# A change to a kernel

A Trainium2 kernel in raw Bass. Each change is traced through the code before it is run; then its result is given, and at the end why.

## The inputs

From the reference program:

~~~python
D_MODEL = 2048
BATCH = 1
SEQ = 256
DEPTH = 1
D_MIX = D_MODEL
CONV_W = D_MIX // 2
CONV_GROUPS = 16
GLA_HEADS = 4
GLA_DV = D_MIX - CONV_W
HEAD_V = GLA_DV // GLA_HEADS
GLA_DK = GLA_DV // 2
HEAD_K = GLA_DK // GLA_HEADS
GATE_RANK = 16
GATE_TAU = 16
CHUNK = 64
CONV_K = 3
D_FF = 5632
EPS = 1e-6
D_IN = 3 * CONV_W + 2 * GLA_DK + 2 * GLA_DV + GATE_RANK
POOL_WIDTH = D_MODEL // 2
POOL_WINDOWS = (2, 4, 8, 16)
POOL_GROUPS = len(POOL_WINDOWS)
POOL_GROUP_DIM = POOL_WIDTH // POOL_GROUPS
SB_HEAD_DIM = 128
SB_HEADS = (D_MODEL // 2) // SB_HEAD_DIM
SB_WIDTH = SB_HEADS * SB_HEAD_DIM
N_BRANCHES = 2
IN_WIDTH = POOL_WIDTH + 3 * SB_WIDTH + N_BRANCHES * D_MODEL
D_FF_2 = 4 * D_MODEL
Q_BLOCK = 128
N_MOD = 6
_drawn_inputs = setup_inputs
def setup_inputs(seed=0):
    out = dict(first_inputs(seed))
    for name, value in second_inputs(seed + 1).items():
        if name != "x":
            out[name + "_2"] = value
    return out
def setup_inputs(seed=0):
    import zlib
    import numpy as np
    out = dict(_drawn_inputs(seed))
    spreads = {}
    factors = {'b_mod': 3.36,
     'mix_post_w': 3.42,
     'gate_b': 8.0,
     'gla_norm_w': 7.634,
     'ffn_pre_w': 2.916,
     'ffn_post_w': 3.796,
     'norm1_w_2': 5.67,
     'q_norm_w_2': 8.0,
     'k_norm_w_2': 8.0,
     'pool_scale_2': 3.938,
     'norm2_w_2': 8.0}
    for name, (base, spread) in spreads.items():
        noise = np.random.default_rng([zlib.crc32(name.encode()), seed]).standard_normal(out[name].shape)
        drawn = base * np.exp(spread * noise) if base else spread * noise
        out[name] = __import__('jax').numpy.asarray(drawn.astype(out[name].dtype))
    for name, factor in factors.items():
        out[name] = (out[name] * factor).astype(out[name].dtype)
    return out
~~~

## The kernel

This version passes the check below. Parts that the changes do not touch are left out, as marked.

~~~python
from contextlib import ExitStack
from dataclasses import dataclass
import concourse.bass as bass
from concourse import mybir
F32 = mybir.dt.float32
F32R = mybir.dt.float32r
BF16 = mybir.dt.bfloat16
U8 = mybir.dt.uint8
ALU = mybir.AluOpType
ACT = mybir.ActivationFunctionType
EPS = 1e-6
T = 256
NRAW = 4
NUNIT = 4
# ... lines 15 to 62 left out
JOBS = [j for js in STAGES for j in js]
INDEX = {id(j): n for n, j in enumerate(JOBS)}
# ... lines 65 to 68 left out
BANK_OF, USE_OF = {}, {}
# ... lines 70 to 72 left out
        BANK_OF[_n], USE_OF[_n] = _count % NBANK, _count // NBANK
# ... lines 74 to 76 left out
LOADS, UNITS, UNITS_OF = [], [], []
# ... lines 78 to 82 left out
def loads_of(jobs):
    out = []
    for j in jobs:
        n, k, units = INDEX[id(j)], 0, []
# ... lines 87 to 114 left out
SLOTS = [ls for ls in QKV]
AT_ALR = len(SLOTS)
# ... lines 117 to 119 left out
AT_NORM1 = len(SLOTS)
SLOTS += slots_of(O_UP, L_FFN) + [[]]
AT_NORM2 = len(SLOTS)
# ... lines 123 to 126 left out
AT_NORM3 = len(SLOTS)
SLOTS += slots_of(O_FF1, L_FF2) + [[]] * DRAIN
NSLOT = len(SLOTS)
# ... lines 130 to 186 left out
SPLITS = [[] for _ in range(NSLOT)]
# ... lines 188 to 205 left out
def build(nc, A, out):
    with ExitStack() as ctx:
        def sb(name, shape, dt=F32, on=ctx):
            return on.enter_context(nc.sbuf_tensor(name, shape, dt))
        def ps(name, shape):
            return ctx.enter_context(nc.psum_tensor(name, shape, F32))
        def sem(name):
            return ctx.enter_context(nc.semaphore(name))
        V, S, PE, G, SP = nc.vector, nc.scalar, nc.tensor, nc.gpsimd, nc.sync
        X = sb("X", [128, 16, T])
        H = sb("H", [128, 16, 2 * T], F32R)
        raw = sb("raw", [128, NRAW, 2048])
        WH = sb("WH", [128, NUNIT, 1024], F32R)
        WL = sb("WL", [128, NUNIT, 1024], F32R)
        cols = sb("cols", [128, NCOLS])
        mods = sb("mods", [128, 2, 96])
        eff = sb("eff", [128, 64])
        cb = sb("cb", [128, 2048])
        mean = sb("mean", [128, 128])
        neg_low = sb("neg_low", [128, 128])
        strict = sb("strict", [128, 128])
        masks = sb("masks", [128, 8, 128], U8)
# ... lines 228 to 234 stand in the diff
        with ExitStack() as front:
            raw2 = sb("raw2", [128, NRAW, 2048], on=front)
        with ExitStack() as mix:
            Y = sb("Y", [128, 16, 2 * T], F32R, mix)
            Q1 = sb("Q1", [128, 4, T], on=mix)
            K1 = sb("K1", [128, 4, T], on=mix)
            PF = sb("PF", [128, 2, 4, T], on=mix)
            QK = sb("QK", [128, 8, T], on=mix)
            VN = sb("VN", [128, 2, 1024], on=mix)
            D = sb("D", [128, 8, 128], on=mix)
# ... lines 245 to 254 left out
        with ExitStack() as mix2:
            M = sb("M", [128, 16, T], on=mix2)
            YAB = sb("YAB", [128, 8, 2 * T], F32R, mix2)
            gt = sb("gt", [128, 4, T], on=mix2)
# ... lines 259 to 273 left out
        zero = eps[:, 2:3].bitcast(BF16)[:, 0:1]
        pre_bias = eff[:, 48:64]
        xr = [QK[:, k, :] for k in range(8)] + [VN[:, k // 4, k % 4 * T:(k % 4 + 1) * T] for k in range(8)]
        ALR = D[0:RANK, 0:2, :].rearrange("p a n -> p (a n)")
        w2 = OFF[0:16, :, :].rearrange("p a n -> p (a n)")
        Pf, Ff = PF[:, 0, :, :], PF[:, 1, :, :]
        QS, KS = QK[:, 0:4, :], QK[:, 4:8, :]
        oT = PF[:, :, :, :].rearrange("p a h t -> p (a h) t")
        vn = VN[:, :, :].rearrange("p a n -> p (a n)")
# ... lines 283 to 289 stand in the diff
        y_out = [QK[:, j, :] for j in range(8)] + [PF[:, j // 4, j % 4, :] for j in range(8)]
        wp = AT[:, 0:2048].rearrange("p (g c e) -> p g c e", g=4, c=2)
        invc = AT[:, 2048:3072].rearrange("p (g t) -> p g t", g=4)
        mean_r, neg_low_r, neg_one_r = exact[:, 0, :], exact[:, 1, :], exact[:, 2, :]
        U2, W2 = M[:, 0:8, :], M[:, 8:16, :]
        Z2d = VN2[:, :, :].rearrange("p a (b t) -> p (a b) t", t=T)
        at4 = AT[:, :].rearrange("p (b h k) -> p b h k", b=4, h=2)
        AL, AN, AB = at4[:, 0, :, :], at4[:, 1, :, :], at4[:, 2, :, :]
        at4r = ATr[:, :].rearrange("p (b h k) -> p b h k", b=4, h=2)
# ... lines 299 to 306 stand in the diff
            table, at, *rest = LOADS[l]
            if l in L_ALR:
                w = A[table][at].rearrange("p (k c) -> p k c", k=16)[:, :, 0:RANK]
                return [(raw_of(slot)[:, 0:16 * RANK].rearrange("p (k c) -> p k c", k=16), w)]
            if l in BESIDE:
                w = A[table].rearrange("j p c -> p j c")[:, :, 256 * at:256 * at + 256]
                dst = raw_of(slot).rearrange("p (j c) -> p j c", j=8)
                if l in O_UP:
                    return [(dst[:, 0:4, :], w[:, 0:4, :]), (dst[:, 4:8, :], w[:, 44:48, :])]
                j0 = rest[0] if rest else 0
                return [(dst, w[:, j0:j0 + 8, :])]
            n = sum(len(UNITS[u]) for u in UNITS_OF[l]) * 128
            return [(raw_of(slot)[:, 0:n], A[table][at, rest[0]] if rest else A[table][at])]
        s_c, s_c2, s_cols, s_small, s_w2, s_mask, s_wp, s_store = (
            sem(x) for x in ("s_c", "s_c2", "s_cols", "s_small", "s_w2", "s_mask", "s_wp", "s_store"))
        s_x = [sem(f"s_x{i}") for i in range(4)]
        s_raw = [sem(f"s_raw{i}") for i in range(2 * NRAW)]
        s_hi, s_lo, s_unit = sem("s_hi"), sem("s_lo"), sem("s_unit")
        s_low, s_taken = sem("s_low"), [sem(f"s_taken{i}") for i in range(NBANK)]
        s_cb, s_cact, s_mod, s_eff = sem("s_cb"), sem("s_cact"), sem("s_mod"), sem("s_eff")
        s_const = sem("s_const")
# ... lines 328 to 333 stand in the diff
            sem(x) for x in ("s_gpe", "s_gact", "s_gdve", "s_gq", "s_gfp", "s_gd"))
        s_hpe, s_hact, s_hdve = sem("s_hpe"), sem("s_hact"), sem("s_hdve")
        s_exact = sem("s_exact")
        s_yc, s_yr, s_f, s_ya, s_yb, s_mg, s_f2 = (
            sem(x) for x in ("s_yc", "s_yr", "s_f", "s_ya", "s_yb", "s_mg", "s_f2"))
        s_cv, s_cvh, s_rp, s_rh = (sem(x) for x in ("s_cv", "s_cvh", "s_rp", "s_rh"))
        s_ut, s_uc, s_us, s_up, s_fh = (sem(x) for x in ("s_ut", "s_uc", "s_us", "s_up", "s_fh"))
        s_gas, s_gap, s_gbs, s_mm, s_mh = (sem(x) for x in ("s_gas", "s_gap", "s_gbs", "s_mm", "s_mh"))
        s_f2r, s_f2h, s_xf, s_y2 = (sem(x) for x in ("s_f2r", "s_f2h", "s_xf", "s_y2"))
        s_o, s_ot, s_oc, s_og, s_op, s_oh, s_fo = (
            sem(x) for x in ("s_o", "s_ot", "s_oc", "s_og", "s_op", "s_oh", "s_fo"))
        s_gh, s_f2o = sem("s_gh"), sem("s_f2o")
        s_own_act, s_own_dve = sem("s_own_act"), sem("s_own_dve")
        EFF_GATE_MIX, EFF_A1, EFF_S1, EFF_GATE_FFN, EFF_A2, EFF_S2 = 1, 2, 3, 4, 5, 6
        EFF_GATE1, EFF_A3, EFF_S3, EFF_GATE2 = 7, 8, 9, 10
# ... lines 349 to 363 left out
        def wait_taken(eng, n):
            eng.wait_ge(s_taken[BANK_OF[n]], USE_OF[n] + 1)
        def opening_of(use):
            return [u for l in (O_UP, O_PROJ, O_FF1)[use] for u in UNITS_OF[l]]
# ... lines 368 to 406 left out
        def tensor():
# ... lines 408 to 446 left out
            def run(ls, which):
                for t in range(len(UNITS[UNITS_OF[ls[0]][which]])):
                    for l in ls:
# ... lines 450 to 455 left out
                        mm = run_tile(n, kk, WH[:, u % NUNIT, c], WL[:, u % NUNIT, c])
                        if t == len(UNITS[u]) - 1:
                            mm.then_inc(s_unit, 1)
            def run_beside(l, which):
# ... lines 460 to 469 left out
                for t, (n, _) in enumerate(UNITS[u]):
                    mm = PE.matmul(acc(n), WH[:, u % NUNIT, t * 128:(t + 1) * 128], H[:, k, T:2 * T], start=False,
                                   stop=(k == 15 and t % 2 == 1))
                mm.then_inc(s_unit, 1)
            def run_v(l, which):
# ... lines 475 to 477 left out
                for half in range(2):
                    hi = H[:, k, half * 128:half * 128 + 128]
                    lo = H[:, k, T + half * 128:T + half * 128 + 128]
                    for c in range(2):
# ... lines 482 to 484 left out
                        mm = PE.matmul(PS[half][:, b], lo, WH[:, u % NUNIT, b], start=False, stop=(k == 15))
# ... lines 486 to 490 left out
            def clear(half, again):
                for c in range(2):
                    zeros(PS[half][:, c * 512:(c + 1) * 512])
                for _ in range(again):
                    zeros(PS[half][:, 512:1024], start=False)
            def start_up():
                PE.wait_ge(s_const, 2)
                PE.wait_ge(s_c, 16)
                for c, b in enumerate((PM[2][:, :], PM[3][:, :], PS[1][:, 0:512], PS[1][:, 512:1024])):
                    PE.matmul(b, mean[0:1, :], cb[0:1, c * 512:(c + 1) * 512], start=True, stop=True).then_inc(s_cb, 1)
                zeros(PM[0][:, :])
                zeros(PM[1][:, :])
                PE.wait_ge(s_cact, 1)
                zeros(PM[2][:, :])
                zeros(PM[3][:, :])
                PE.wait_ge(s_sqadd, 3)
# ... lines 507 to 527 stand in the diff
                    wait_taken(PE, N_ALR)
                    PE.wait_ge(s_at, 5)
                    for hd in range(4):
                        mm = PE.matmul(PS[0][:, hd * T:(hd + 1) * T], w2[:, hd * 128:(hd + 1) * 128], ALR, start=True,
                                       stop=True)
                    mm.then_inc(s_gpe, 1)
                elif 24 <= h <= 56 and h % 4 == 0:
                    lev = (h - 24) // 4 - 1
                    Pb = PS[(lev + 1) % 2]
# ... lines 537 to 543 left out
                    for hd in range(4):
                        if lev == 7:
                            mm = PE.matmul(Pb[:, hd * 128:(hd + 1) * 128], KS[:, hd, 0:128], QS[:, hd, 128:256],
                                           start=True, stop=True)
                            continue
                        for b in range(2):
                            t = slice(b * 128, (b + 1) * 128)
                            if lev < 0:
                                mm = PE.matmul(Pb[:, (2 * hd + b) * 128:(2 * hd + b + 1) * 128], K1[:, hd, t],
                                               Q1[:, hd, t], start=True, stop=True)
                            else:
                                mm = PE.matmul(Pb[:, (2 * hd + b) * 64:(2 * hd + b + 1) * 64], KS[:, hd, t],
                                               queries(QS[:, hd, t], lev), start=True, stop=True)
                    mm.then_inc(s_gpe, 1)
                elif h in (58, 59):
# ... lines 559 to 562 left out
                    for hh in range(2):
                        hd = 2 * half + hh
                        for e in range(2):
# ... lines 566 to 570 left out
                            mm = PE.matmul(Pb[:, c0 + 128:c0 + 256], v1, D[:, 2 * hd + 1, :], start=False, stop=True)
                    mm.then_inc(s_gpe, 1)
                elif h == 62:
# ... lines 574 to 576 left out
                    for hd in range(4):
                        mm = PE.matmul(PS[0][:, hd * T:(hd + 1) * T], mean[:, :], qv[:, hd, 0, :], start=True, stop=True)
                    mm.then_inc(s_gpe, 1)
            def heads(h):
                if h in (22, 24):
                    half = (h - 22) // 2
                    PE.wait_ge(s_hdve, 6)
                    PE.wait_ge(s_wp, 32)
                    PE.wait_ge(s_rstd, 5)
                    for gg in range(2):
                        g = 2 * half + gg
                        for e in range(2):
                            for c in range(2):
                                c0 = (2 * gg + e) * T
                                mm = PE.matmul(PS[half][:, c0:c0 + T], wp[:, g, c, e * 128:(e + 1) * 128],
                                               W2[:, 2 * g + c, :], start=(c == 0), stop=(c == 1))
                    mm.then_inc(s_hpe, 1)
                elif h in (34, 50):
                    first = h == 34
                    PE.wait_ge(s_hdve, 8 if first else 10)
# ... lines 597 to 599 left out
                    for half in range(2):
                        for c in range(2):
# ... lines 602 to 604 left out
                            mm = PE.matmul(b, mean_r, ATr[:, t], start=False, stop=True)
                    mm.then_inc(s_hpe, 1)
                for pair, name in pair_steps(h):
                    if name == "scores":
                        if pair == 0:
                            PE.wait_ge(s_hdve, 11)
                            PE.wait_ge(s_hact, 18)
                        else:
                            PE.wait_ge(s_hdve, 11 + 6 * (pair - 1) + 2)
                        for j in range(2):
                            hd = 2 * pair + j
                            PE.matmul(ZP[:, j, 0:256], K2[:, hd, 0:128], Q2[:, hd, :], start=True, stop=True)
                            mm = PE.matmul(ZP[:, j, 256:384], K2[:, hd, 128:256], Q2[:, hd, 128:256],
                                           start=True, stop=True)
                        mm.then_inc(s_hpe, 1)
                    elif name == "later":
                        PE.wait_ge(s_hdve, 11 + 6 * pair + 4)
# ... lines 622 to 634 stand in the diff
                        for j in range(2):
                            hd = 2 * pair + j
                            v0, v1 = VN2[:, 0, hd * 128:(hd + 1) * 128], VN2[:, 1, hd * 128:(hd + 1) * 128]
                            PE.matmul(FP[:, j, 0:128], v0, AB[:, j, 0:128], start=True, stop=True)
                            PE.matmul(FP[:, j, 128:256], v0, AB[:, j, 128:256], start=True, stop=False)
                            mm = PE.matmul(FP[:, j, 128:256], v1, AB[:, j, 256:384], start=False, stop=True)
                        mm.then_inc(s_hpe, 1)
            def side(s, half):
                if AT_ALR <= s < AT_NORM1:
                    gla(2 * (s - AT_ALR + 7) + half)
                elif AT_NORM2 <= s < AT_GB:
                    heads(2 * (s - AT_NORM2 - 1) + half)
            start_up()
            for s, ls in enumerate(SLOTS):
# ... lines 649 to 669 stand in the diff
                elif s == AT_NORM3 + 12:
                    PE.wait_ge(s_gh, 2)
                    for c in range(2):
                        beat(PS[1][:, c * 512:(c + 1) * 512])
                for n in DONE[s]:
                    if USE_OF[n]:
                        PE.wait_ge(s_taken[BANK_OF[n]], USE_OF[n])
                    else:
                        PE.wait_ge(s_at, BANK_OF[n] + 1)
                if s < AT_ALR:
# ... lines 680 to 701 left out
        def scalar():
            own = [0]
            def step(ins):
                ins.then_inc(s_own_act, 1)
                own[0] += 1
                S.wait_ge(s_own_act, own[0])
            def round_unit(u):
# ... lines 709 to 712 left out
                S.copy(part(WH), w).then_inc(s_hi, 1)
            def low_half(n):
                S.wait_ge(s_unit, JOB_ENDS[n])
                if USE_OF[n]:
                    S.wait_ge(s_taken[BANK_OF[n]], USE_OF[n])
# ... lines 718 to 723 stand in the diff
                step(S.activation(dst[:, :], src, ACT.Ln, bias=eps[:, 0:1]))
                S.activation(dst[:, :], dst[:, :], ACT.Exp, scale=-0.5).then_inc(s_rstd, 1)
            def round_h(t, i):
                S.activation(H[:, i, 0:T], t, ACT.Identity, bias=eff[:, 16 + i:17 + i]).then_inc(s_hh, 1)
            def make_h(use):
                units = opening_of(use)
                for i in range(16):
                    S.wait_ge(s_td, 16 * use + i + 1)
                    round_h(tmps[:, i % 4, :], i)
                    if i + 2 < 16:
                        round_unit(units[i + 2])
            def y_squares(use, i, y, g):
                if i >= 2:
                    S.wait_ge(s_yadd, 15 * use + i - 1)
                S.activation(SQ[use][:, i % 2, 0, :], y, ACT.Square).then_inc(s_ysq, 1)
                S.activation(SQ[use][:, i % 2, 2, :], y, ACT.Square, scale=g).then_inc(s_yz, 1)
            def behind(n, lag):
# ... lines 741 to 747 left out
                elif j.kind == "conv":
                    i = j.i % 8
                    U = cv[:, 2 + i % 2, 0:T]
# ... lines 751 to 759 left out
                    elif lag == 3 and j.i < 8:
                        wait_taken(S, n)
                        S.copy(Y[:, i, 0:T], U).then_inc(s_cvh, 1)
                elif j.kind == "r":
                    if lag == 1:
# ... lines 765 to 767 left out
                        S.activation(Q1[:, j.i % 4, :], acc(n), ACT.Silu).then_inc(s_taken[BANK_OF[n]], 1)
                    if lag == (2 if j.i < 7 else 1):
                        S.wait_ge(s_rp, j.i + 1)
                        S.copy(Y[:, 8 + j.i, 0:T], oT[:, j.i, :]).then_inc(s_rh, 1)
                elif j.kind == "out" and lag == 1:
                    S.wait_ge(s_unit, JOB_ENDS[n])
                    if j.i == 0:
# ... lines 775 to 781 stand in the diff
                    i0 = j.i % 44 - 4
                    dst = (ug, uv)[j.i // 44][:, i0 % 2, :]
                    if lag == 2:
                        wait_taken(S, n)
                        if i0 >= 2:
                            S.wait_ge(s_f, i0 - 1)
                        S.activation(dst, ub[:, 2 * (j.i // 44) + i0 % 2, 2:T + 2], ACT.Copy,
                                     scale=col("ffn_conv_w", 3 * j.i + 2)).then_inc(s_ut, 1)
                    elif lag == 3 and j.i < 44:
                        S.wait_ge(s_uc, 2 * i0 + 1)
                        S.activation(dst, dst, ACT.Silu).then_inc(s_us, 1)
                    elif lag == 4 and j.i >= 44:
# ... lines 794 to 796 left out
                        S.copy(FB[j.g % 2][:, (i0 + 4) % 11, 0:T], dst).then_inc(s_fh, 1)
                elif j.kind == "down" and j.g == 3 and lag == (2 if j.i < 14 else 1):
                    wait_taken(S, n)
# ... lines 800 to 806 stand in the diff
                    g = gt[:, j.i % 4 - 1:j.i % 4 + 1, :]
                    S.activation(g, g, ACT.Sigmoid).then_inc(s_gas, 1)
                elif j.kind == "gb" and lag == 2:
                    wait_taken(S, n)
                    S.activation(gt[:, 0, :], gt[:, 0, :], ACT.Sigmoid).then_inc(s_gbs, 1)
                elif j.kind == "bup" and lag == 2:
                    S.wait_ge(s_mm, j.i + 1)
                    S.copy(MG[:, j.i, 0:T], M[:, j.i, :]).then_inc(s_mh, 1)
                elif j.kind == "wo" and lag == 1:
                    wait_taken(S, n)
# ... lines 817 to 823 stand in the diff
                    if j.g >= 2:
                        S.wait_ge(s_unit, JOB_ENDS[FF2_LAST[j.g - 2]])
                    S.copy(FC[j.g % 2][:, j.i % 16, 0:T], gr[:, j.i % 3, :]).then_inc(s_f2h, 1)
            def gla(h):
                if h == 19:
                    S.wait_ge(s_gpe, PE_GATE)
                    for hd in range(4):
                        ins = S.activation(Pf[:, hd, :], PS[0][:, hd * T:(hd + 1) * T], ACT.Identity,
                                           bias=col("gate_b", hd))
                    ins.then_inc(s_gact, 1)
                elif h == 20:
# ... lines 835 to 838 left out
                    S.activation(Ff, Ff, ACT.Ln, bias=1.0).then_inc(s_gact, 1)
# ... lines 840 to 860 left out
                elif h == 63:
                    load_ln()
                    S.wait_ge(s_gpe, PE_NORM)
                    step(S.activation(K1[:, :, :], PS[0][:, :].rearrange("p (a n) -> p a n", n=T), ACT.Ln,
                                      bias=eps[:, 0:1], scale=8.0))
                    S.activation(K1[:, :, :], K1[:, :, :], ACT.Exp, scale=-0.5).then_inc(s_gact, 1)
            def heads(h):
# ... lines 868 to 875 left out
                elif h in (31, 47):
                    first = h == 31
                    src, n0 = (Q2, N_Q2) if first else (K2, N_K2)
# ... lines 879 to 967 left out
            def side(s, half):
                if s < AT_NORM1:
                    gla(2 * (s - AT_ALR + 7) + half)
                elif AT_NORM2 <= s < AT_GB:
                    heads(2 * (s - AT_NORM2 - 1) + half)
            for i in (2, 3):
                S.dma_start(X[:, 4 * i:4 * i + 4, :], A["x"][:, 4 * i:4 * i + 4, :]).then_inc(s_x[i], 16)
            S.dma_start(cols[:, :], A["cols"]).then_inc(s_cols, 16)
            for i, sq in enumerate((Q1[:, :, :], K1[:, :, :], Pf, Ff)):
# ... lines 977 to 979 left out
            for c, b in enumerate((PM[2][:, :], PM[3][:, :], PS[1][:, 0:512], PS[1][:, 512:1024])):
                ins = S.activation(cb[:, c * 512:(c + 1) * 512], b, ACT.Silu, scale=2048.0)
            ins.then_inc(s_cact, 1)
# ... lines 983 to 990 stand in the diff
                    round_unit(UNITS_OF[l][k % 2])
                S.wait_ge(s_mod, MOD_COUNT[0, 16 + k])
                S.activation(eff[:, k:k + 1], mods[:, 0, 16 + k:17 + k], ACT.Identity, bias=pre_bias[:, k:k + 1],
                             scale=col("mix_pre_w", k))
                S.wait_ge(s_mod, MOD_COUNT[0, k])
                step(S.activation(eff[:, 16 + k:17 + k], mods[:, 0, k:k + 1], ACT.Identity, bias=col("b_mod", k)))
# ... lines 997 to 999 left out
                t, a = tmps[:, k % 4, :], eff[:, k:k + 1]
                S.activation(H[:, k, 0:T], xr[k], ACT.Identity, bias=eff[:, 16 + k:17 + k], scale=a)
                S.activation(t, xr[k], ACT.Identity, bias=eff[:, 16 + k:17 + k], scale=a).then_inc(s_hh, 1)
# ... lines 1003 to 1005 left out
            for l, parts in ((QKV[7][0], [(Q1[:, 2 * b:2 * b + 2, :], PM[b], 128.0 ** -0.5) for b in range(2)]
                              + [(K1[:, 2 * b:2 * b + 2, :], PM[2 + b], 1.0) for b in range(2)]),
                             (QKV[7][1], [(VN[:, half, :], PS[half], 1.0) for half in range(2)])):
                S.wait_ge(s_unit, UNIT_ENDS[UNITS_OF[l][1]])
                for dst, b, f in parts:
                    if l == QKV[7][1]:
                        S.copy(dst, b[:, :]).then_inc(s_at, 1)
                    else:
                        S.activation(dst, b[:, :].rearrange("p (j t) -> p j t", j=2), ACT.Copy, scale=f).then_inc(s_at, 1)
            for s in range(AT_ALR, NSLOT):
# ... lines 1016 to 1030 stand in the diff
                    S.wait_ge(s_c2, 16)
                    S.activation(cb[:, :], cb[:, :], ACT.Silu).then_inc(s_cact, 1)
                if s == AT_OUT:
                    results(s)
                for l in SPLITS[s] if s > AT_ALR else []:
                    for u in UNITS_OF[l]:
# ... lines 1037 to 1042 left out
        def vector():
            own = [0]
            def step(ins):
                ins.then_inc(s_own_dve, 1)
                own[0] += 1
                V.wait_ge(s_own_dve, own[0])
            def rest_unit(u):
                _, w, part = unit_src(u)
                V.wait_ge(s_hi, u + 1)
                V.tensor_tensor(part(WL), w, part(WH).bitcast(F32), ALU.subtract).then_inc(s_lo, 1)
# ... lines 1053 to 1059 left out
            def mod_cols(dst, which, tile, wname, plus_one, bias, j=0, n=16):
                V.wait_ge(s_mod, max(MOD_COUNT[which, tile + j + k] for k in range(n)))
                src = mods[:, which, tile + j:tile + j + n]
                ins = V.tensor_tensor(dst, src, col(bias, tile + j, n), ALU.add)
                if plus_one:
                    step(ins)
                    ins = V.tensor_scalar(dst, dst, 1.0, None, ALU.add)
                if wname:
                    step(ins)
                    ins = V.tensor_tensor(dst, dst, col(wname, j, n), ALU.mult)
                ins.then_inc(s_eff, 1)
# ... lines 1071 to 1097 left out
            def behind(n, lag):
                j = JOBS[n]
                if j.kind == "conv":
                    MP, i = cv[:, 1, :], j.i % 8
                    U = cv[:, 2 + i % 2, 0:T]
# ... lines 1103 to 1137 left out
                elif j.kind == "up":
                    b, i0 = j.i // 44, j.i % 44 - 4
                    U, dst = ub[:, 2 * b + i0 % 2, :], (ug, uv)[b][:, i0 % 2, :]
# ... lines 1141 to 1292 left out
            def heads(h):
# ... lines 1294 to 1305 left out
                elif h == 18:
# ... lines 1307 to 1311 left out
                    for g in range(4):
                        src = (W2, Z2d, W2, Z2d)[g]
                        ins = V.tensor_tensor(W2[:, 2 * g:2 * g + 2, :], src[:, 2 * g:2 * g + 2, :],
# ... lines 1315 to 1333 left out
                elif h in (36, 52):
                    first = h == 36
                    src, w = (Q2, qc[:, 0:1]) if first else (K2, col("k_norm_w_2"))
# ... lines 1337 to 1347 left out
                for pair, name in pair_steps(h):
# ... lines 1349 to 1354 left out
                    elif name == "less":
# ... lines 1356 to 1358 left out
                        for jj in range(2):
                            ins = V.scalar_tensor_tensor(out=AN[:, jj, :], in0=z[:, jj, :], scalar=0.0, in1=AL[:, jj, :],
                                                         op0=ALU.max, op1=ALU.add)
                        ins.then_inc(s_hdve, 1)
                    elif name == "plus":
                        for jj in range(2):
                            ins = V.scalar_tensor_tensor(out=AB[:, jj, :], in0=z[:, jj, :], scalar=0.0, in1=AL[:, jj, :],
                                                         op0=ALU.min, op1=ALU.subtract)
                        ins.then_inc(s_hdve, 1)
                    elif name == "strict":
                        V.wait_ge(s_hdve, 11 + 6 * pair + 1)
                        for jj in range(2):
                            nd = AN[:, jj, :].rearrange("p (b n) -> p b n", b=3)[:, 0:3:2, :]
                            ins = V.tensor_tensor(nd, nd, diag, ALU.mult)
                        ins.then_inc(s_hdve, 1)
                    elif name == "low":
                        V.wait_ge(s_hact, 18 + 5 * pair + 2)
                        V.tensor_tensor(AW, AN, AH.bitcast(F32), ALU.subtract).then_inc(s_hdve, 1)
# ... lines 1377 to 1383 stand in the diff
                            bd = AB[:, jj, :].rearrange("p (b n) -> p b n", b=3)[:, 0:3:2, :]
                            ins = V.tensor_tensor(bd, bd, diag, ALU.mult)
                        ins.then_inc(s_hdve, 1)
            def side(s, half):
                if s < AT_NORM1:
                    gla(2 * (s - AT_ALR + 7) + half)
                elif AT_NORM2 <= s < AT_GB:
                    heads(2 * (s - AT_NORM2 - 1) + half)
# ... lines 1392 to 1395 left out
            def openings(s):
                if AT_NORM1 + 9 <= s < AT_NORM1 + 9 + 4 * 8:
# ... lines 1398 to 1402 left out
                    elif at == 3:
                        V.wait_ge(s_og, p + 1)
                        V.tensor_tensor(co[:, 1, :], co[:, 1, :], co[:, 0, :], ALU.mult).then_inc(s_op, 1)
# ... lines 1406 to 1408 left out
                elif s in (AT_NORM3 + 9, AT_NORM3 + 11):
                    half = (s - AT_NORM3 - 9) // 2
                    V.wait_ge(s_gh, half + 1)
# ... lines 1412 to 1429 stand in the diff
                    if y_of and i < 16:
                        V.wait_ge(s_own_dve, at)
                        V.tensor_tensor(X[:, i, :], X[:, i, :], y_of(i), ALU.add).then_inc(s_xd, 1)
                def scaled(i):
                    if i < 16:
# ... lines 1435 to 1450 stand in the diff
                    V.wait_ge(s_hh, 16 * (use + 1) + i + 1)
                    rest_h(tmps[:, i % 4, :], i)
                    gated(i + 3)
                    if i + 2 < 16:
                        rest_unit(units[i + 2])
                    new_x(i + 3, own[0])
            V.memset(mean[:, :], 1.0 / 2048).then_inc(s_const, 1)
            V.memset(eps[:, 2:3], 0.0)
            V.memset(eps[:, 0:1], EPS).then_inc(s_const, 1)
            V.wait_ge(s_cols, 16)
            V.scalar_tensor_tensor(out=pre_bias, in0=col("b_mod", 16, 16), scalar=1.0, in1=col("mix_pre_w", 0, 16),
                                   op0=ALU.add, op1=ALU.mult).then_inc(s_pre, 1)
            V.wait_ge(s_sq, 2)
            V.tensor_tensor(Q1[:, :, :], Q1[:, :, :], K1[:, :, :], ALU.add).then_inc(s_sqadd, 1)
# ... lines 1465 to 1468 left out
            for k in range(16):
                mod(0, 16 + k)
                mod(0, k)
                if k in (0, 2, 5, 8):
                    i = (0, 2, 5, 8).index(k)
                    V.wait_ge(s_rstd, 1)
                    dst = QK[:, 4 * i:4 * i + 4, :] if i < 2 else VN[:, i - 2, :].rearrange("p (a t) -> p a t", t=T)
                    V.tensor_tensor(dst, X[:, 4 * i:4 * i + 4, :],
                                    rstd[:, :].rearrange("p (a t) -> p a t", a=1).broadcast_to([128, 4, T]),
                                    ALU.mult).then_inc(s_xr, 1)
# ... lines 1479 to 1481 left out
                rest(H[:, k, :], tmps[:, k % 4, :]).then_inc(s_h, 1)
# ... lines 1483 to 1485 left out
            for s in (AT_ALR - 1, AT_ALR):
                for l in SPLITS[s]:
                    for u in UNITS_OF[l]:
                        rest_unit(u)
            for which, tile in MODS_AT[AT_ALR - 1]:
                mod(which, tile)
# ... lines 1492 to 1518 stand in the diff
                if s != AT_OUT:
                    results(s)
                side(s, 1)
                for which, tile in MODS_AT[s]:
# ... lines 1523 to 1528 stand in the diff
                G.dma_start(dst[:, :], A["mats"][k]).then_inc(s_small, 16)
            G.wait_ge(s_mod, MOD_COUNT[0, 95])
            G.dma_start(cb[:, :], A["c_2"].broadcast_to([128, 2048])).then_inc(s_c2, 16)
            G.wait_ge(s_h, 48)
            G.dma_start(AT[:, 0:2048], A["w_pool_2"]).then_inc(s_wp, 16)
            G.dma_start(invc, A["inv_count"].broadcast_to([128, 4, T])).then_inc(s_wp, 16)
        JOB_OF = {(j.kind, j.g, j.i): n for n, j in enumerate(JOBS)}
        LOAD_OF = {u: l for l, us in enumerate(UNITS_OF) for u in us}
        LOW_COUNT = {n: c + 1 for c, n in enumerate(LOWS)}
        DOWN_LAST = [JOB_OF["down", g, 15] for g in range(4)]
        FF2_LAST = [JOB_OF["ff2", g, 15] for g in range(4)]
# ... lines 1540 to 1608 left out
~~~

## The check

Each version is built for the chip and then run in the instruction-level simulator with its race detector on. The run must end, and the outputs must be finite and agree with the reference within bounds. A version can fail by a data race, a semaphore race, a deadlock, NaN or inf, wrong values, a read of memory that it has not written, or a refusal by the build. The simulator fills memory that was never written with NaN and refuses most reads of bytes that still belong to an earlier tile.

## Change 1, to the kernel above

~~~diff
--- before.py
+++ after.py
@@ -228,7 +228,8 @@
         tmps = sb("tmps", [128, 4, T])
         rstd = sb("rstd", [128, T])
         rstd2 = sb("rstd2", [128, T])
-        SX = sb("SX", [128, T])
+        ident = sb("ident", [128, 128])
+        tok = sb("tok", [128, 16])
         eps = sb("eps", [128, 8])
         PM = [ps(f"PM{i}", [128, 512]) for i in range(NBANK)]
         PS = [ps(f"PS{i}", [128, 1024]) for i in range(2)]
@@ -283,7 +284,8 @@
         SQ = [b[:, 0:6 * T].rearrange("p (r q t) -> p r q t", r=2, q=3) for b in (vn, fb)]
         ST = [D[:, 0:6, :].rearrange("p a n -> p (a n)").rearrange("p (q t) -> p q t", q=3),
               fb[:, 6 * T:9 * T].rearrange("p (q t) -> p q t", q=3)]
-        S0, S2, S3, S23 = PS[0][:, 0:T], PS[0][:, 2 * T:3 * T], PS[0][:, 3 * T:4 * T], PS[0][:, 2 * T:4 * T]
+        S0, S0_TOK = PS[0][:, 0:T], PS[0][:, 512:514]
+        sx, ty, ry, tx, rx, u_tok = (tok[:, 2 * i:2 * i + 2] for i in range(6))
         y2 = Y2[:, :, :].rearrange("p a t -> p (a t)")
         uo = y2[:, 0:8 * (T + 2)].rearrange("p (j t) -> p j t", j=8)
         co = y2[:, 8 * (T + 2):8 * (T + 2) + 2 * T].rearrange("p (b t) -> p b t", b=2)
@@ -299,8 +301,16 @@
         AH, AW = at4r[:, 0, :, :], at4r[:, 1, :, :]
         ZP = PS[0][:, :].rearrange("p (h k) -> p h k", h=2)
         FP = PS[1][:, :].rearrange("p (h k) -> p h k", h=2)
+        F0 = PS[1][:, 0:512].rearrange("p (h k) -> p h k", h=2)
+        F1 = PS[1][:, 512:768].rearrange("p (h k) -> p h k", h=2)
         def col(name, i=0, n=1):
             return cols[:, COLS[name] + i:COLS[name] + i + n]
+        def joint_job(use, i):
+            return JOB_OF[("out", "down", "wo")[use], 3 if use == 1 else 0, 12 + i]
+        def totals(use):
+            return PM[BANK_OF[joint_job(use, 0)]][:, 0:2], PM[BANK_OF[joint_job(use, 1)]][:, 0:4]
+        def on_all_of(use, i):
+            return PM[BANK_OF[joint_job(use, i)]][:, 0:T]
         def raw_of(slot):
             return raw[:, slot, :] if slot < NRAW else raw2[:, slot - NRAW, :]
         def load_aps(l, slot):
@@ -328,6 +338,7 @@
         s_sq, s_sqadd, s_pre, s_xr, s_at = (sem(x) for x in ("s_sq", "s_sqadd", "s_pre", "s_xr", "s_at"))
         s_sqmm, s_ysq, s_yz, s_xz, s_yadd, s_ysum, s_u, s_rstd = (
             sem(x) for x in ("s_sqmm", "s_ysq", "s_yz", "s_xz", "s_yadd", "s_ysum", "s_u", "s_rstd"))
+        s_rt, s_rc, s_bc, s_ident, s_sx = (sem(x) for x in ("s_rt", "s_rc", "s_bc", "s_ident", "s_sx"))
         s_xd = sem("s_xd")
         s_td, s_hh, s_h = (sem(x) for x in ("s_td", "s_hh", "s_h"))
         s_gpe, s_gact, s_gdve, s_gq, s_gfp, s_gd = (
@@ -507,21 +518,59 @@
                 for i in range(4):
                     mm = PE.matmul(S0, mean[:, :], Q1[:, i, :], start=(i == 0), stop=(i == 3))
                 mm.then_inc(s_sqmm, 1)
+                for half in range(2):
+                    for i in range(4):
+                        mm = PE.matmul(S0_TOK[:, half:half + 1], Q1[:, i, half * 128:half * 128 + 128], mean[:, 0:1],
+                                       start=(i == 0), stop=(i == 3))
+                mm.then_inc(s_sqmm, 1)
+            def by_token(dst, terms, stop):
+                for half in range(2):
+                    mm = PE.matmul(dst[:, half:half + 1], terms[:, half * 128:half * 128 + 128], mean[:, 0:1],
+                                   start=False, stop=(stop and half == 1))
+                return mm
+            def empty(use, i):
+                wait_taken(PE, joint_job(use, i))
+                PE.matmul(PM[BANK_OF[joint_job(use, i)]][:, 0:8], zero.broadcast_to([128, 128]),
+                          zero.broadcast_to([128, 8]), start=True, stop=False)
+            def on_all(use, i, r):
+                wait_taken(PE, joint_job(use, i))
+                PE.wait_ge(s_ident, 16)
+                b = PM[BANK_OF[joint_job(use, i)]]
+                for half in range(2):
+                    mm = PE.matmul(b[:, half * 128:half * 128 + 128], r[:, half:half + 1].broadcast_to([128, 128]),
+                                   ident[:, :], start=True, stop=True)
+                mm.then_inc(s_bc, 1)
             def y_sums(use):
+                b0, b1 = totals(use)
+                empty(use, 0)
+                empty(use, 1)
                 PE.wait_ge(s_yadd, 15 * (use + 1))
-                PE.matmul(S0, mean[:, :], ST[use][:, 0, :], start=True, stop=False)
+                by_token(b0, ST[use][:, 0, :], False)
+                for q in (1, 2):
+                    by_token(b1[:, 2 * q - 2:2 * q], ST[use][:, q, :], False)
                 PE.wait_ge(s_ysq, 16 * (use + 1))
-                PE.matmul(S0, mean[:, :], SQ[use][:, 1, 0, :], start=False, stop=True).then_inc(s_ysum, 1)
-                PE.matmul(S23, mean[:, :], ST[use][:, 1:3, :].rearrange("p q t -> p (q t)"), start=True, stop=False)
+                by_token(b0, SQ[use][:, 1, 0, :], True).then_inc(s_ysum, 1)
                 PE.wait_ge(s_yz, 16 * (use + 1))
                 PE.wait_ge(s_xz, 16 * (use + 1))
-                PE.matmul(S23, mean[:, :], SQ[use][:, 1, 1:3, :].rearrange("p q t -> p (q t)"), start=False,
-                          stop=True).then_inc(s_ysum, 1)
+                by_token(b1[:, 0:2], SQ[use][:, 1, 1, :], False)
+                by_token(b1[:, 2:4], SQ[use][:, 1, 2, :], True).then_inc(s_ysum, 1)
+                PE.wait_ge(s_rc, 2 * use + 1)
+                on_all(use, 2, ry)
+                clear(1, 1)
+                PE.wait_ge(s_rc, 2 * use + 2)
+                on_all(use, 3, rx)
+                clear(0, 1)
             def x_sums():
+                b0, _ = totals(2)
+                empty(2, 0)
                 PE.wait_ge(s_yadd, 45)
-                PE.matmul(S0, mean[:, :], gt[:, 2, :], start=True, stop=False)
+                by_token(b0, gt[:, 2, :], False)
                 PE.wait_ge(s_ysq, 48)
-                PE.matmul(S0, mean[:, :], gt[:, 1, :], start=False, stop=True).then_inc(s_ysum, 1)
+                by_token(b0, gt[:, 1, :], True).then_inc(s_ysum, 1)
+                clear(1, 1)
+                PE.wait_ge(s_rc, 5)
+                on_all(2, 3, rx)
+                clear(0, 1)
             def gla(h):
                 if h == 18:
                     PE.wait_ge(s_w2, 16)
@@ -622,13 +671,12 @@
                         PE.wait_ge(s_exact, 3)
                         if pair:
                             PE.wait_ge(s_yb, 2 * pair)
-                        for j in range(2):
-                            PE.matmul(FP[:, j, 0:256], neg_low_r, AH[:, j, 0:256], start=True, stop=False)
-                            PE.matmul(FP[:, j, 0:256], neg_low_r, AW[:, j, 0:256], start=False, stop=False)
-                            PE.matmul(FP[:, j, 128:256], neg_one_r, AH[:, j, 256:384], start=False, stop=False)
-                            PE.matmul(FP[:, j, 128:256], neg_one_r, AW[:, j, 256:384], start=False, stop=True)
-                            PE.matmul(FP[:, j, 256:384], neg_low_r, AH[:, j, 256:384], start=True, stop=False)
-                            mm = PE.matmul(FP[:, j, 256:384], neg_low_r, AW[:, j, 256:384], start=False, stop=True)
+                        PE.matmul(F0, neg_low_r, AH[:, :, 0:256], start=True, stop=False)
+                        PE.matmul(F0, neg_low_r, AW[:, :, 0:256], start=False, stop=False)
+                        PE.matmul(F0[:, :, 128:256], neg_one_r, AH[:, :, 256:384], start=False, stop=False)
+                        PE.matmul(F0[:, :, 128:256], neg_one_r, AW[:, :, 256:384], start=False, stop=True)
+                        PE.matmul(F1, neg_low_r, AH[:, :, 256:384], start=True, stop=False)
+                        mm = PE.matmul(F1, neg_low_r, AW[:, :, 256:384], start=False, stop=True)
                         mm.then_inc(s_hpe, 1)
                     elif name == "out":
                         PE.wait_ge(s_hdve, 11 + 6 * pair + 6)
@@ -649,21 +697,12 @@
                 if s == AT_NORM1:
                     PE.wait_ge(s_gact, ACT_RSTD)
                     y_sums(0)
-                    clear(1, 8)
-                    PE.wait_ge(s_u, 1)
-                    clear(0, 8)
                 elif s == AT_NORM2:
                     PE.wait_ge(s_o, 2)
                     y_sums(1)
-                    clear(1, 8)
-                    PE.wait_ge(s_u, 2)
-                    clear(0, 8)
                 elif s == AT_NORM3:
                     PE.wait_ge(s_hdve, 11 + 6 * 3 + 2)
                     x_sums()
-                    clear(1, 8)
-                    PE.wait_ge(s_rstd, 6)
-                    clear(0, 2)
                 if s == AT_NORM1 + 9:
                     PE.wait_ge(s_o, 2)
                     beat(PS[1][:, 0:512])
@@ -718,6 +757,10 @@
                 S.copy(low(n), bank(n)[:, T:2 * T]).then_inc(s_low, 1)
             def load_ln():
                 S.preload_act_table_set("natural_log")
+            def load_root():
+                S.preload_act_table_set("sqrt_and_others")
+            def root(dst, src):
+                S.activation(dst, src, ACT.Sqrt, bias=eps[:, 0:1]).then_inc(s_rt, 1)
             def load_logs():
                 S.preload_act_table_set("natural_log_exp_and_others")
             def to_rstd(dst, src):
@@ -775,7 +818,7 @@
                         S.wait_ge(s_yr, 8)
                         S.wait_ge(s_eff, EFF_GATE_MIX)
                     elif j.i == 2:
-                        load_ln()
+                        load_root()
                     y_squares(0, j.i, acc(n), eff[:, 32 + j.i:33 + j.i])
                     S.copy(y_out[j.i], acc(n)).then_inc(s_taken[BANK_OF[n]], 1)
                 elif j.kind == "up":
@@ -800,7 +843,7 @@
                     if j.i == 0:
                         S.wait_ge(s_eff, EFF_GATE_FFN)
                     elif j.i == 2:
-                        load_ln()
+                        load_root()
                     y_squares(1, j.i, Y2[:, j.i, :], eff[:, 32 + j.i:33 + j.i])
                 elif j.kind == "ga" and lag == 2 and j.i % 2:
                     wait_taken(S, n)
@@ -817,7 +860,7 @@
                     if j.i >= 2:
                         S.wait_ge(s_yadd, 30 + j.i - 1)
                     if j.i == 4:
-                        load_ln()
+                        load_root()
                     S.activation(gt[:, j.i % 2, :], X[:, j.i, :], ACT.Square).then_inc(s_ysq, 1)
                 elif j.kind == "ff1" and lag == 2:
                     S.wait_ge(s_f2r, j.i - 7)
@@ -983,8 +1026,9 @@
             load_ln()
             S.wait_ge(s_const, 2)
             S.wait_ge(s_sqmm, 1)
-            S.copy(SX[:, :], S0)
             to_rstd(rstd, S0)
+            S.wait_ge(s_sqmm, 2)
+            S.copy(sx, S0_TOK).then_inc(s_sx, 1)
             S.wait_ge(s_pre, 1)
             for k in range(16):
                 for l in QKV[k // 2]:
@@ -1016,15 +1060,20 @@
                 if s in (AT_NORM1, AT_NORM2):
                     use = (AT_NORM1, AT_NORM2).index(s)
                     S.wait_ge(s_ysum, 2 * use + 1)
-                    to_rstd(rstd, S0)
-                    load_ln()
+                    root(ty, totals(use)[0])
                     S.wait_ge(s_u, use + 1)
-                    to_rstd(rstd2, SX[:, :])
+                    root(tx, sx)
+                    S.wait_ge(s_bc, 2 * use + 1)
+                    S.copy(rstd[:, :], on_all_of(use, 2)).then_inc(s_rstd, 1)
+                    S.wait_ge(s_bc, 2 * use + 2)
+                    S.copy(rstd2[:, :], on_all_of(use, 3)).then_inc(s_rstd, 1)
                     S.wait_ge(s_eff, (EFF_S1, EFF_S2)[use])
                     make_h(use)
                 elif s == AT_NORM3:
                     S.wait_ge(s_ysum, 5)
-                    to_rstd(rstd2, S0)
+                    root(tx, totals(2)[0])
+                    S.wait_ge(s_bc, 5)
+                    S.copy(rstd2[:, :], on_all_of(2, 3)).then_inc(s_rstd, 1)
                     S.wait_ge(s_eff, EFF_S3)
                     make_h(2)
                 if s == AT_C2:
@@ -1377,7 +1426,8 @@
                     elif name == "add":
                         V.wait_ge(s_hpe, 6 + 3 * pair)
                         V.wait_ge(s_hdve, 11 + 6 * pair + 2)
-                        V.tensor_tensor(AB, AB, FP[:, :, 0:384], ALU.add).then_inc(s_hdve, 1)
+                        V.tensor_tensor(AB[:, :, 0:256], AB[:, :, 0:256], F0, ALU.add)
+                        V.tensor_tensor(AB[:, :, 256:384], AB[:, :, 256:384], F1, ALU.add).then_inc(s_hdve, 1)
                     elif name == "diagonal":
                         V.wait_ge(s_hact, 18 + 5 * pair + 3)
                         for jj in range(2):
@@ -1412,18 +1462,22 @@
                     f = FC[0][:, 4 * half:4 * half + 4, :]
                     V.tensor_tensor(f[:, :, T:2 * T], go[:, :, :], f[:, :, 0:T].bitcast(F32), ALU.subtract).then_inc(s_f2o, 1)
             def mean_square(use):
-                u = tmps[:, 3, :]
+                xy, yy = totals(use)[1][:, 0:2], totals(use)[1][:, 2:4]
+                V.wait_ge(s_rt, 2 * use + 1)
+                V.reciprocal(ry, ty).then_inc(s_rc, 1)
+                V.wait_ge(s_rc, 2 * use + 1)
                 V.wait_ge(s_ysum, 2 * use + 2)
-                V.wait_ge(s_rstd, 2 * use + 2)
-                step(V.tensor_tensor(u, S3, rstd[:, :], ALU.mult))
-                step(V.scalar_tensor_tensor(out=u, in0=S2, scalar=2.0, in1=u, op0=ALU.mult, op1=ALU.add))
-                step(V.tensor_tensor(u, u, rstd[:, :], ALU.mult))
-                V.tensor_tensor(SX[:, :], SX[:, :], u, ALU.add).then_inc(s_u, 1)
+                step(V.tensor_tensor(u_tok, yy, ry, ALU.mult))
+                step(V.scalar_tensor_tensor(out=u_tok, in0=xy, scalar=2.0, in1=u_tok, op0=ALU.mult, op1=ALU.add))
+                step(V.tensor_tensor(u_tok, u_tok, ry, ALU.mult))
+                V.wait_ge(s_sx, 1)
+                V.tensor_tensor(sx, sx, u_tok, ALU.add).then_inc(s_u, 1)
             def make_h(use, y_of):
                 units = opening_of(use)
                 def gated(i):
                     if y_of and i < 16:
-                        V.scalar_tensor_tensor(out=y_of(i), in0=y_of(i), scalar=eff[:, 32 + i:33 + i], in1=rstd[:, :],
+                        V.scalar_tensor_tensor(out=y_of(i), in0=y_of(i), scalar=eff[:, 32 + i:33 + i],
+                                               in1=on_all_of(use, 2) if i < 3 else rstd[:, :],
                                                op0=ALU.mult, op1=ALU.mult).then_inc(s_own_dve, 1)
                         own[0] += 1
                 def new_x(i, at):
@@ -1435,16 +1489,24 @@
                         if y_of:
                             V.wait_ge(s_xd, 16 * use + i + 1)
                         V.scalar_tensor_tensor(out=tmps[:, i % 4, :], in0=X[:, i, :], scalar=eff[:, i:i + 1],
-                                               in1=rstd2[:, :], op0=ALU.mult, op1=ALU.mult).then_inc(s_td, 1)
-                for i in range(3):
-                    gated(i)
-                    if i:
-                        new_x(i - 1, own[0] - 1)
+                                               in1=on_all_of(use, 3) if i < 2 else rstd2[:, :],
+                                               op0=ALU.mult, op1=ALU.mult).then_inc(s_td, 1)
+                if y_of:
+                    V.wait_ge(s_bc, 2 * use + 1)
+                    gated(0)
+                V.wait_ge(s_rt, 2 * use + (2 if y_of else 1))
+                V.reciprocal(rx, tx).then_inc(s_rc, 1)
+                gated(1)
+                new_x(0, own[0] - 1)
+                V.wait_ge(s_eff, (EFF_S1, EFF_S2, EFF_S3)[use])
+                V.wait_ge(s_bc, 2 * use + (2 if y_of else 1))
+                scaled(0)
+                new_x(1, own[0])
+                gated(2)
+                scaled(1)
                 new_x(2, own[0])
-                V.wait_ge(s_eff, (EFF_S1, EFF_S2, EFF_S3)[use])
+                rest_unit(units[1])
                 V.wait_ge(s_rstd, (3, 5, 6)[use])
-                scaled(0)
-                scaled(1)
                 for i in range(16):
                     if i:
                         scaled(i + 1)
@@ -1492,27 +1554,27 @@
             for s in range(AT_ALR, NSLOT):
                 if s in (AT_NORM1, AT_NORM2):
                     use = (AT_NORM1, AT_NORM2).index(s)
-                    mod_cols(eff[:, 0:16], *((0, 64, "ffn_pre_w", True, "b_mod"), (1, 16, "norm1_w_2", True, "b_ada_2"))[use])
-                    mod_cols(eff[:, 16:32], *((0, 48, None, False, "b_mod"), (1, 0, None, False, "b_ada_2"))[use])
                     for j in range(4):
                         taken(JOB_OF[("out", "down")[use], 3 * use, 15 - j])
-                    for u in opening_of(use)[0:2]:
-                        rest_unit(u)
                     mean_square(use)
                     make_h(use, (lambda i: y_out[i]) if use == 0 else (lambda i: Y2[:, i, :]))
                     if use == 0:
                         V.memset(ub[:, :, 0:2], 0.0)
                         V.memset(uo[:, :, 0:2], 0.0).then_inc(s_const, 1)
                 elif s == AT_NORM3:
-                    mod_cols(eff[:, 0:16], 1, 64, "norm2_w_2", True, "b_ada_2")
-                    mod_cols(eff[:, 16:32], 1, 48, None, False, "b_ada_2")
                     for j in range(4):
                         taken(JOB_OF["wo", 0, 15 - j])
                     make_h(2, None)
                 if s == AT_OUT:
                     results(s)
-                for l in SPLITS[s] if s > AT_ALR and s not in (AT_NORM1 - 2, AT_NORM2 - 2) else []:
-                    for u in UNITS_OF[l]:
+                if s + 1 in (AT_NORM1, AT_NORM2, AT_NORM3):
+                    use = (AT_NORM1, AT_NORM2, AT_NORM3).index(s + 1)
+                    mod_cols(eff[:, 0:16], *((0, 64, "ffn_pre_w", True, "b_mod"), (1, 16, "norm1_w_2", True, "b_ada_2"),
+                                             (1, 64, "norm2_w_2", True, "b_ada_2"))[use])
+                    mod_cols(eff[:, 16:32], *((0, 48, None, False, "b_mod"), (1, 0, None, False, "b_ada_2"),
+                                              (1, 48, None, False, "b_ada_2"))[use])
+                for l in SPLITS[s] if s > AT_ALR else []:
+                    for u in UNITS_OF[l][0:1] if s in (AT_NORM1 - 2, AT_NORM2 - 2, AT_NORM3 - 2) else UNITS_OF[l]:
                         rest_unit(u)
                 side(s, 0)
                 openings(s)
@@ -1523,6 +1585,7 @@
                     mod(which, tile)
         def pool():
             G.wait_ge(s_h, 12)
+            G.dma_start(ident[:, :], A["mats"][0]).then_inc(s_ident, 16)
             G.dma_start(w2, A["gate_w2"]).then_inc(s_w2, 16)
             G.dma_start(D[:, :, :], A["masks"]).then_inc(s_mask, 16)
             for dst, k in ((neg_low, 1), (strict, 2)):
~~~

### Trace

1. Hunks in order.
- Allocations: `SX` (1024 B per partition) goes, `ident` (512 B) and `tok` (64 B) come.
- Views: `S0_TOK` is columns 512:514 of `PS[0]`; six two-column views of `tok`; `F0` is columns 0:512 and `F1` columns 512:768 of `PS[1]`.
- `totals` and `on_all_of` place data in the PM banks of the last four jobs.
- Semaphores `s_rt, s_rc, s_bc, s_ident, s_sx` are added.
- PE: per-token sums in `start_up`, `y_sums`, `x_sums`; broadcasts by `on_all`; `clear` moved inside; the suffix matmuls merged over heads.
- ACT: `root` with Sqrt, `load_root`, copies into `rstd` and `rstd2`.
- DVE: the `add` step is split, `mean_square` runs on two columns, `make_h` is reordered, `mod_cols` moves one slot earlier, and `rest_unit` for opening units 0 and 1 moves.
- Pool queue: one DMA for `ident`.

2. Space and names. 1024 B leave and 576 B arrive, so SBUF shrinks. PSUM is unchanged: four PM banks plus two PS tensors of two banks. `sx` is columns 0:2 and `u_tok` columns 10:12 of a 16-column tensor, in range. No name `SX`, `S2`, `S3` or `S23` remains in the printed lines.

3. Start-up sums. Q1 holds squares; the new matmul has stationary `Q1[:, i, half*128:...]` and moving `mean[:, 0:1]`, giving [128,1] with token on the partition. Half 0 runs i=0..3 with start at i=0. Half 1 then starts in the same bank and clears its written bits, but half 0 is already complete and its data stay. ACT reads `S0` in bank 0 of `PS[0]` while PE writes bank 1. ACT then waits `s_sqmm` 2 and copies `sx`. The later V projection into `PS[0]` consumes H, which ACT writes after that copy; its exact wait is left out.

4. Accumulation in the totals. `empty(use, 0)` waits for the bank to be taken and writes zeros to columns 0:8 with start=True. Bits 0..7 are set with data 0. `by_token` with start=False adds to columns 0:2 of `b0` and 0:4 of `b1`. No second start occurs in either bank, so no partial sum is lost. For use 0, `b0` gets `ST[:,0]` and `SQ[:,1,0]`; `b1[:,0:2]` gets q=1 and `b1[:,2:4]` gets q=2, matching `xy` and `yy`.

5. Do ACT and PE meet in a bank? `s_ysum` 1 releases `root(ty, b0)` while PE still writes `b1`: separate banks, provided jobs 12..15 take four banks. `BANK_OF` is `_count % NBANK`, and four consecutive jobs give four banks. DVE reads `b1` only after `s_ysum` 2.

6. Counts by hand. `s_rt`: ty 1, tx 2; 3, 4; then 5. DVE waits 2*use+1 and 2*use+2, and 5 for use 2. `s_rc`: ry 1, rx 2; 3, 4; rx 5. PE waits 1, 2, 3, 4, 5. `s_bc`: 1, 2, 3, 4, 5, with the same waits. `s_rstd`: 1 at the front, 2 and 3, 4 and 5, then 6, against `(3, 5, 6)`. `s_u`: 1, 2. All agree.

7. Circular wait at a norm? PE: totals, then waits ry. DVE: ty from ACT, ry, then `b1`, then `s_u`. ACT: ty, then waits `s_u`, tx, then `s_bc`. DVE waits `s_bc` 1, which PE gives after ry; then rx needs tx, already issued by ACT ahead of its `s_bc` wait. PE broadcasts rx. The chain moves forward for uses 0 and 1. For use 2 it is tx, rx, broadcast, also forward.

8. Broadcast arithmetic. out[m,n] = sum over k of r[k]·ident[k,n] = r[n], if `A["mats"][0]` is the identity. The array's construction is left out. `PE.wait_ge(s_ident, 16)` orders the DMA.

9. Overwriting of `tok`. tx of use 1 is written after ACT waited on earlier `s_bc`. `sx` is added to by DVE in use 1 after DVE waited `s_rt` 2 and 3. rx is rewritten after DVE waited the `s_bc` that ends PE's read. The first `sx` add waits `s_sx`.

10. `make_h` trips. With own = a: gated(0) gives a+1, gated(1) a+2, `new_x(0, own-1)` waits a+1. `new_x(1)` waits a+2, gated(2) gives a+3, `new_x(2)` waits a+3. `scaled(0)` waits `s_xd` 16·use+1 and `scaled(1)` +2, both issued before. The loop at i=0 goes on to gated(3), which reads `rstd` after the `s_rstd` wait. With `y_of` None nothing is gated.

11. Can the next PM job overwrite a broadcast still being read? DVE's PSUM reads (gated 0..2, scaled 0..1) precede its first `rest_h`; ACT's copies precede its first `round_h`. A matmul that waits for `s_h` is therefore behind all readers. Openings appear to live in PS, which `clear` zeroes; the bank mapping and the first start are left out.

12. Two readers of one bank. After `s_bc` 2*use+1, ACT runs `S.copy(rstd[:, :], on_all_of(use, 2))` and DVE runs gated(0) with `in1=on_all_of(use, 2)`. Nothing orders them. The Trainium skill's PSUM page counts read against read by two engines on one bank and quadrant as a collision on silicon. As memory ordering there is no write, so it is no ordinary data race. Whether the check counts concurrent reads is not shown. The suspicion stays open.

13. Clears. `clear(1, 1)` follows the same producer waits as before; `clear(0, 1)` no longer needs `s_u`, since `PS[0]` has no reader in the norms now.

14. Suffix merge. `F0` is 2×256 = 512 columns, one bank; `AH[:, :, 0:256]` has the same shape. `F0[:, :, 128:256]` receives 2×128 of `AH[:, :, 256:384]`. `F1` starts its own bank with 2×128. Per head the sums equal the old ones. DVE reads both after `s_hpe`; the second add carries the increment behind the first on one FIFO engine. `out` writes FP after the DVE count.

15. `rest_unit`. At NORM-2 unit 0 of the opening load, in `make_h` unit 1, then units 2..15: order 0,1,2.. keeps `s_lo` in sequence, if that slot's split holds just the opening load of two units. For the first two norms the old skip implies it; for the third the list is left out.

16. `mod_cols` one slot earlier waits `s_mod`, while DVE's `mod` calls come at slot ends. Tiles due in `MODS_AT[NORM-1]` would block DVE on itself; that table is left out. The `s_eff` order gate, A, S stays. Columns 0:32 of `eff` have no reader in that slot.

17. Numerics. Sqrt with bias eps then reciprocal equals the old Ln/Exp form. `load_root` precedes the roots; Copy and Identity are filler in every set.

18. Weighing. Every printed count and order closes. The riskiest new access is the PM broadcast, closed against later writes by the `s_hh`/`s_h` chain; the open risks are the shared reads of step 12 and the earlier `s_mod` waits of step 16. The forecast is a pass, with moderate confidence.

Verdict before the run: it passes the check (chance of passing: 69 in 100).

### Result

The version failed with a data race.

~~~text
PsumBankConflict: PSUM bank conflict (core 0): Activation READ(PM3) and the earlier DVE READ(PM3) both use PSUM bank 3, partitions 0-31, and nothing orders them: the earlier instruction is DVE instruction #462 and engine Activation is only synchronized with DVE instructions through #461.
Prior Instruction I-22836 : DVE TensorScalarPtr wait:S[s_bc]>=1 out=[dt.float32@QK_set:[[2048, 128], [1, 256]]] in=[dt.float32@QK_set:[[2048, 128], [1, 256]], dt.float32@eff_set+32:[[64, 128], [1, 1]], dt.float32@PM3_set:[[512, 128], [1, 256]]] op0=AluOpType.mult reverse0=False op1=AluOpType.mult reverse1=False apply_transpose=False is_tensor_scalar_addr=False is_scalar_tensor_tensor=True is_tensor_tensor_scan=False negate_second_output=False  update:S[s_own_dve]++1
Current Instruction I-17655 : ACT TensorCopy wait:S[s_bc]>=1 out=[dt.float32@rstd_set:[[256, 128], [1, 256]]] in=[dt.float32@PM3_set:[[512, 128], [1, 256]]]  update:S[s_rstd]++1
~~~

## Trying a fix

Step 12: the pair on `PM3` is DVE #462, `gated(0)`, and ACT's `rstd` copy; ACT is synchronized only through DVE #461. `rstd2` copies against `scaled(0)`, `scaled(1)` repeat it, use 2 included. ACT must wait for `scaled(1)`, `s_td` 16·use+2, which keeps DVE's early reads.

~~~diff
--- before.py
+++ after.py
@@ -1065,4 +1065,5 @@
                     root(tx, sx)
                     S.wait_ge(s_bc, 2 * use + 1)
+                    S.wait_ge(s_td, 16 * use + 2)
                     S.copy(rstd[:, :], on_all_of(use, 2)).then_inc(s_rstd, 1)
                     S.wait_ge(s_bc, 2 * use + 2)
@@ -1074,4 +1075,5 @@
                     root(tx, totals(2)[0])
                     S.wait_ge(s_bc, 5)
+                    S.wait_ge(s_td, 34)
                     S.copy(rstd2[:, :], on_all_of(2, 3)).then_inc(s_rstd, 1)
                     S.wait_ge(s_eff, EFF_S3)
~~~

All five direct broadcast reads by DVE precede or are the second `s_td` increment of a norm, so both copies follow them. Up to `scaled(1)` DVE needs `s_rt`, `s_bc`, `s_eff` and its own counts, never the new copies, so no cycle forms. Space is unchanged. The left-out `MODS_AT` table and the later reuse of the PM banks could still hide a second fault; a pass is likelier. Chance of passing: 80 in 100.

The patched version passed the check.

The pass confirms that ordering both copies behind `scaled(1)` removes the conflict; no chip run was made. It is a cure: one engine finishes with each bank before the other starts. DVE's early PSUM reads stay; the overlap of ACT's copies with them goes. For the `rstd` copy a wait for `gated(2)` would do, since that is its bank's last DVE reader. "All five" holds for two norms; the third has two such reads. The list of what DVE needs up to `scaled(1)` leaves out `s_ysum` and `s_sx`, for which `mean_square` waits; both are raised without the new copies. The body of `taken` is left out, so that it closes no cycle rests on the run, which ended.

## Why change 1 failed

The check requires an order between two engines on one PSUM bank and the same partitions, even when both only read. Before the change DVE took the scales from `rstd` and `rstd2` in SBUF, behind `s_rstd`, so the broadcast had no second PSUM reader. A run on a chip can be harmed too when the two reads overlap: the Trainium skill's PSUM page measures overlapping ScalarE and VectorE reads as `PSUM_COLLISION`, mostly with wrong data.

The trace in hindsight. Step 12 reached the exact pair and cited the page that calls it a collision. Its wrong turn was to leave the matter open with "Whether the check counts concurrent reads is not shown". An unordered pair on one bank, which the cited page counts as a collision, was ground enough to forecast a failure.

Step 18 then wrote "Every printed count and order closes", which contradicts step 12, and forecast a pass.

Step 13 is loose as well: in `y_sums`, `clear(1, 1)` now comes after the wait on `s_rc` and after `on_all(use, 2, ry)`, so its waits are not the same as before. That is harmless.

The other doubt, `mod_cols` one slot earlier in step 16, stands unchanged in the patched version, which passed, so it was no fault under the check. Steps 6 and 10 hold on the deciding counts, and the patch rests on the order that step 10 traces.

To carry over. When a change makes two engines read one PSUM bank and quadrant, as here a ScalarE copy and VectorE operands released by the same semaphore, look for an order between the two reads. An unordered read against read on one bank and quadrant is a conflict to the check and, when the reads overlap, a collision on trn2, whether or not they touch the same bytes.
